# A change to a kernel

A Trainium2 kernel in raw Bass. Each change is traced through the code before it is run; then its result is given, and at the end why.

## The inputs

From the reference program:

~~~python
D_MODEL = 1024
BATCH = 1
SEQ = 256
DEPTH = 1
HEAD_DIM = 64
N_HEADS = D_MODEL // HEAD_DIM
MOBA_HEADS = N_HEADS // 2
DIL_HEADS = N_HEADS - MOBA_HEADS
MOBA_WIDTH = MOBA_HEADS * HEAD_DIM
DIL_WIDTH = DIL_HEADS * HEAD_DIM
MIX_WIDTH = MOBA_WIDTH + DIL_WIDTH
IN_WIDTH = 3 * MIX_WIDTH
MOBA_BLOCK = 256
MOBA_TOPK = 3
MOBA_Q_CHUNK = 32
DIL_PAIRS = ((128, 1), (512, 4), (2048, 16))
DIL_BLOCK = 128
REL_BUCKETS = 32
REL_MAX_EXACT = 16
REL_MAX_DIST = 2048
PEER_HEADS = 8
PEER_N_KEYS = 128
PEER_N_EXPERTS = PEER_N_KEYS * PEER_N_KEYS
PEER_TOPK = 16
PEER_DK = 128
PEER_CHUNK = 128
DEEPNORM_ALPHA = (2 * DEPTH) ** 0.25
DEEPNORM_BETA = (8 * DEPTH) ** -0.25
LN_EPS = 1e-5
NEG_INF = -1e30
kernel_name = "hybrid_moba_dilated_peer_block"
_drawn_inputs = setup_inputs
def setup_inputs(seed: int = 0) -> dict:
    key = jax.random.key(seed)
    ks = jax.random.split(key, 17)
    f32 = jnp.float32
    def nrm(k, shape, s):
        return jax.random.normal(k, shape, f32) * s
    beta = DEEPNORM_BETA
    col_scale = jnp.concatenate([
        jnp.ones((2 * MOBA_WIDTH,), f32), jnp.full((MOBA_WIDTH,), beta, f32),
        jnp.ones((2 * DIL_WIDTH,), f32), jnp.full((DIL_WIDTH,), beta, f32)])
    return {
        "x": nrm(ks[0], (BATCH, SEQ, D_MODEL), 1.0),
        "c": nrm(ks[1], (BATCH, D_MODEL), 1.0),
        "w_ada": nrm(ks[2], (DEPTH, D_MODEL, 6 * D_MODEL), 0.2 * D_MODEL ** -0.5),
        "b_ada": nrm(ks[3], (DEPTH, 6 * D_MODEL), 0.01),
        "w_in": nrm(ks[4], (DEPTH, D_MODEL, IN_WIDTH), D_MODEL ** -0.5) * col_scale,
        "rel_bias": nrm(ks[5], (N_HEADS, REL_BUCKETS), 0.2),
        "gn_moba": 1.0 + nrm(ks[6], (DEPTH, MOBA_WIDTH), 0.02),
        "gn_dil": 1.0 + nrm(ks[7], (DEPTH, DIL_WIDTH), 0.02),
        "w_out": nrm(ks[8], (DEPTH, MIX_WIDTH, D_MODEL), beta * MIX_WIDTH ** -0.5),
        "ln1_g": 1.0 + nrm(ks[9], (DEPTH, D_MODEL), 0.02),
        "ln1_b": nrm(ks[10], (DEPTH, D_MODEL), 0.02),
        "w_q_peer": nrm(ks[11], (DEPTH, D_MODEL, PEER_HEADS * PEER_DK), D_MODEL ** -0.5),
        "sub_keys": nrm(ks[12], (DEPTH, 2, PEER_N_KEYS, PEER_DK // 2), (PEER_DK // 2) ** -0.5),
        "peer_u": nrm(ks[13], (DEPTH, PEER_N_EXPERTS, D_MODEL), beta * D_MODEL ** -0.5),
        "peer_v": nrm(ks[14], (DEPTH, PEER_N_EXPERTS, D_MODEL), beta),
        "ln2_g": 1.0 + nrm(ks[15], (DEPTH, D_MODEL), 0.02),
        "ln2_b": nrm(ks[16], (DEPTH, D_MODEL), 0.02),
    }
def setup_inputs(seed=0):
    import zlib
    import numpy as np
    out = dict(_drawn_inputs(seed))
    spreads = {}
    factors = {'gn_moba': 11.416, 'gn_dil': 12.071, 'ln2_g': 8.351, 'ln2_b': 8.225}
    for name, (base, spread) in spreads.items():
        noise = np.random.default_rng([zlib.crc32(name.encode()), seed]).standard_normal(out[name].shape)
        drawn = base * np.exp(spread * noise) if base else spread * noise
        out[name] = __import__('jax').numpy.asarray(drawn.astype(out[name].dtype))
    for name, factor in factors.items():
        out[name] = (out[name] * factor).astype(out[name].dtype)
    return out
~~~

## The kernel

This version passes the check below. Parts that the changes do not touch are left out, as marked.

~~~python
import math
from contextlib import ExitStack
import numpy as np
import concourse.bass as bass
from concourse import mybir
F32 = mybir.dt.float32
I32 = mybir.dt.int32
U32 = mybir.dt.uint32
ALU = mybir.AluOpType
ACT = mybir.ActivationFunctionType
AX = mybir.AxisListType
P = 128
D = 1024
T = 256
NT = T // P
KC = D // P
HD = 64
NH = 16
CH = 512
BUCKETS = 32
ROW = 384
MASKED = -1e30
ALPHA = 2.0 ** 0.25
EPS = 1e-5
SCALE = HD ** -0.5
PH = 8
NK = 128
TOPK = 16
SLOTS = PH * TOPK
PAIR = 2 * TOPK
TURNS = SLOTS // PAIR
RING = 8
WRING = 4
TAKEN = -3e38
DIAGS = 4
STREAM = [("ada", 0), ("ada", 1), ("ada", 2), ("ada", 3), ("in", 0), ("in", 1), ("ada", 4), ("ada", 5), ("in", 2),
          ("ada", 6), ("in", 3), ("ada", 7), ("in", 4), ("ada", 8), ("ada", 9), ("in", 5), ("ada", 10), ("ada", 11),
          ("out", 0), ("out", 1), ("q", 0), ("q", 1)]
G1, SH2, SC2, G2 = range(4)
UNITS = [(0, 0, 0, 0), (0, 0, 1, 0), (1, 0, 0, 0), (0, 1, 0, 0), (0, 1, 1, 0), (1, 0, 0, 1), (1, 0, 1, 0), (1, 0, 1, 1),
         (1, 1, 0, 0), (1, 1, 0, 1), (1, 1, 1, 0), (1, 1, 1, 1)]
PLAN = (
    [("bias",)] + [("wsum", c) for c in range(4)] + [("modc",), ("qk", 0, 0), ("qk", 0, 1), ("qk", 1, 0), ("qk", 1, 1)]
    + [("wsum", 4), ("wsum", 5)] + [("tflip", j) for j in range(4)]
    + [("modrow", 0), ("modrow", 1), ("S", 0), ("S", 1), ("v", 0, 0), ("wsum", 6), ("Tr", 0), ("Tr", 1), ("modrow", 2),
       ("v", 0, 1), ("PV", 0), ("PV", 1), ("S", 2), ("qk", 2, 0), ("wsum", 7), ("Tr", 2), ("modrow", 3), ("qk", 2, 1),
       ("PV", 2), ("qk", 3, 0), ("wsum", 8), ("modrow", 4), ("qk", 3, 1), ("wsum", 9)]
    + [("tflip", j) for j in range(4, 8)]
    + [("modrow", 5), ("S", 3), ("S", 4), ("v", 1, 0), ("wsum", 10), ("Tr", 3), ("Tr", 4), ("S", 5), ("PV", 3), ("PV", 4),
       ("v", 1, 1), ("modrow", 6), ("ny", 0), ("Tr", 5), ("S", 6), ("yT", 0, 0), ("yT", 0, 1), ("PV", 5), ("Tr", 6), ("S", 7),
       ("wo", 0, 0), ("PV", 6), ("Tr", 7), ("S", 8), ("wsum", 11), ("wo", 0, 1), ("modrow", 7), ("PV", 7), ("ln1a", 0),
       ("Tr", 8), ("S", 9), ("PV", 8), ("rows2",), ("ln1b", 0), ("Tr", 9), ("S", 10), ("PV", 9), ("hT", 0, 0), ("hT", 0, 1),
       ("Tr", 10), ("S", 11), ("q", 0, 0), ("PV", 10), ("Tr", 11), ("s", 0, 0, 0), ("s", 0, 0, 1), ("PV", 11), ("q", 0, 1),
       ("free", 0), ("ny", 1), ("yT", 1, 0), ("yT", 1, 1), ("route", 0), ("wo", 1, 0), ("free", 1), ("wo", 1, 1), ("free", 2),
       ("ln1a", 1), ("q", 0, 2), ("q", 0, 3), ("s", 0, 1, 0), ("s", 0, 1, 1), ("s", 0, 2, 0), ("s", 0, 2, 1), ("s", 0, 3, 0),
       ("s", 0, 3, 1), ("ln1b", 1), ("hT", 1, 0), ("hT", 1, 1), ("dots", 0), ("dots", 1), ("q", 1, 2), ("slots", 0),
       ("slots", 1), ("dots", 2), ("slots", 2), ("dots", 3), ("slots", 3), ("q", 1, 3), ("route", 1), ("q", 1, 0),
       ("q", 1, 1), ("dots", 4), ("slots", 4), ("dots", 5), ("slots", 5)] + [("s", 1, i, z) for i in range(4) for z in range(2)]
# ... lines 59 to 64 left out
CHUNK = {key: n for n, key in enumerate(STREAM)}
STEP_BANKS = 6
NO_FILL = ("ny", "ln1a", "ln1b", "route", "rows2", "madd", "wsum", "free", "dots", "slots")
FILLS = [s for s in PLAN if s[0] not in NO_FILL]
LATE = [("wo", t, n) for t in range(NT) for n in range(2)]
PLACE = {s: (n % STEP_BANKS, n // STEP_BANKS) for n, s in enumerate(s for s in FILLS if s not in LATE)}
PLACE |= {s: (STEP_BANKS + n % 2, n // 2) for n, s in enumerate(LATE)}
def unit_heads(u):
    t, g, par, half = UNITS[u]
    b0, n = (0, 4) if t == 0 else (2 * half, 2)
    return b0, n, 8 * g + 4 * par + b0
class Steps:
    def __init__(self, eng, sem):
        self.eng, self.sem, self.n = eng, sem, 0
    def then(self, ins):
        ins.then_inc(self.sem, 1)
        self.n = self.n + 1
    def settle(self):
        self.eng.wait_ge(self.sem, self.n)
    def settle_here(self, gate):
        self.settle()
        self.eng.sem_inc(gate, 1)
def build(nc, A, out):
    ctx = ExitStack()
    with ctx:
        def sb(name, shape, dt=F32):
            return ctx.enter_context(nc.sbuf_tensor(name, shape, dt))
        def sem(name):
            return ctx.enter_context(nc.semaphore(name))
        ring = sb("ring", [P, RING, 2 * D])
        wring = ring[:].rearrange("p r c -> p (r c)").rearrange("p (w k n) -> p w k n", w=WRING, k=KC)
# ... lines 96 to 99 left out
        hT = hT_yT[:].rearrange("p (k t) -> p k t", k=KC)
# ... lines 101 to 103 left out
        QT = QT_h2T[:].rearrange("p (b t) -> p b t", b=KC)
        h2T = QT_h2T[:].rearrange("p (t k c) -> p t k c", t=NT, k=KC)
        KT_qT = sb("KT_qT", [P, KC * T])
        KT = KT_qT[:].rearrange("p (b t) -> p b t", b=KC)
# ... lines 108 to 118 left out
        acc = sb("acc", [P, 4, CH])
# ... lines 120 to 123 left out
        onehot = probT[0:BUCKETS, 0, 0:ROW]
        maskrow = probT[0:NH, 1, 0:ROW]
        biasrow = prob[0:NH, 0, 0:ROW]
        relT = sb("relT", [BUCKETS, NH])
        consts = sb("consts", [P, 2 * P + TOPK])
        ident, flip, iota = consts[:, 0:P], consts[:, P:2 * P], consts[:, 2 * P:2 * P + TOPK]
        ones = sb("ones", [P, P])
        zeros = sb("zeros", [P, P])
        cin = sb("cin", [P, KC])
        ctanh = sb("ctanh", [P, KC])
        cact = sb("cact", [P, KC])
        badac = sb("badac", [P, 2 * KC])
        modc = sb("modc", [P, 2 * KC])
# ... lines 137 to 153 left out
        pij = sb("pij", [P, 2, TOPK], U32)
        eq = acc[:, 3, :].rearrange("p (z k n) -> p z k n", z=2, k=TOPK)
        eij = sb("eij", [P, 2, TOPK])
        esum = sb("esum", [P, TOPK])
        bdiff = sb("bdiff", [P, TOPK])
        bexp = sb("bexp", [P, TOPK])
        bsum = sb("bsum", [P, 2])
        e_all = sb("e_all", [P, NT * SLOTS], I32)
        g_all = sb("g_all", [P, NT * SLOTS])
        pre = sb("pre", [P, PAIR])
        gel = sb("gel", [P, PAIR])
        idx = sb("idx", [P, 2, TOPK], I32)
        bank = [ctx.enter_context(nc.psum_tensor(f"bank{i}", [P, CH], F32))[:] for i in range(STEP_BANKS)]
        fsum = ctx.enter_context(nc.psum_tensor("fsum", [P, 2, CH], F32))
        bank += [fsum[:, 0, :], fsum[:, 1, :]]
        bank_full = [sem(f"bank_full{i}") for i in range(len(bank))]
        bank_free = [sem(f"bank_free{i}") for i in range(len(bank))]
        w_in = [sem(f"w_in{i}") for i in range(WRING)]
        c_in, bias_in, xT_in, consts_in, x_in, rows_in, ln_in, gnsk_in = (sem(n) for n in (
            "c_in", "bias_in", "xT_in", "consts_in", "x_in", "rows_in", "ln_in", "gnsk_in"))
        wq_in = {"high": sem("wq_high_in"), "low": sem("wq_low_in")}
        biasrow_out, hankel_in = sem("biasrow_out"), sem("hankel_in")
        tanh_ready, cact_ready, hT_ready = sem("tanh_ready"), sem("cact_ready"), sem("hT_ready")
        acc_ready = sem("acc_ready")
        negmax_ready, exp_ready = sem("negmax_ready"), sem("exp_ready")
        sq_ready, y_normed = sem("sq_ready"), sem("y_normed")
        mean_ready, std_ready = sem("mean_ready"), sem("std_ready")
        normed_ready, x1_ready, h2_ready, rows2_ready = sem("normed_ready"), sem("x1_ready"), sem("h2_ready"), sem("rows2_ready")
        set_ready = sem("set_ready")
        dve_step, act_step, pool_step = sem("dve_step"), sem("act_step"), sem("pool_step")
        dve_gate, pool_gate = sem("dve_gate"), sem("pool_gate")
        best_ready, bexp_ready, e_ready = sem("best_ready"), sem("bexp_ready"), sem("e_ready")
        idx_staged = sem("idx_staged")
        slot_in = [sem(f"slot_in{i}") for i in range(RING)]
        slot_free = sem("slot_free")
        dots_ready, gelu_ready, diag_ready = sem("dots_ready"), sem("gelu_ready"), sem("diag_ready")
        f_ready, f_taken, out_ready, out_done = sem("f_ready"), sem("f_taken"), sem("out_ready"), sem("out_done")
        def filled(eng, step):
            b, n = PLACE[step]
            eng.wait_ge(bank_full[b], n + 1)
            return bank[b]
        def freed(step):
            return bank_free[PLACE[step][0]]
        def settle_bank(eng, step):
            b, n = PLACE[step]
            eng.wait_ge(bank_free[b], n + 1)
        def chunk(eng, key):
            n = CHUNK[key]
            eng.wait_ge(w_in[n % WRING], 16 * (n // WRING + 1))
            return wring[:, n % WRING]
        def query_weights(eng, t, i):
            if t == 0 and i < 2:
                return lambda k, w=chunk(eng, ("q", 0)): w[:, k, :]
            part = "low" if i < 2 else "high"
            eng.wait_ge(wq_in[part], 32)
            w = [half.rearrange("p (k n) -> p k n", n=CH) for half in halves[part]]
            return lambda k: w[k // (KC // 2)][:, k % (KC // 2), :]
        def chunk_used(eng, key):
            m, c = key
            if m == "ada":
                eng.wait_ge(acc_ready, c + 1)
            elif m == "in":
                filled(eng, (("qk", 0, 1), ("qk", 1, 1), ("v", 0, 1), ("qk", 2, 1), ("qk", 3, 1), ("v", 1, 1))[c])
            else:
                raise ValueError("nothing follows this chunk")
        block = ctx.enter_context(nc.Block())
        @block.sync
        def _(sp):
            sp.dma_start(cin[:], A["c"]).then_inc(c_in, 16)
            sp.dma_start(badac[:], A["b_ada_c"]).then_inc(c_in, 16)
            for name, dst in (("relT", relT[:]), ("onehot", onehot), ("maskrow", maskrow)):
                sp.dma_start(dst, A[name]).then_inc(bias_in, 16)
            sp.dma_start(consts[:], A["consts"]).then_inc(consts_in, 16)
            def load(n):
                if n >= WRING:
                    chunk_used(sp, STREAM[n - WRING])
                sp.dma_start(wring[:, n % WRING], A["w"][n].rearrange("p (k n) -> p k n", k=KC)).then_inc(w_in[n % WRING], 16)
            load(0)
            load(1)
            load(2)
            load(3)
            sp.dma_start(xT, A["xT"].rearrange("p (k t) -> p k t", k=KC)).then_inc(xT_in, 16)
            load(4)
            load(5)
            settle_bank(sp, ("bias",))
            sp.dma_start(A["scratch"], biasrow).then_inc(biasrow_out, 16)
            sp.wait_ge(biasrow_out, 16)
            shifts = bass.AP(A["scratch"].tensor, 0, [[1, P], [ROW, NH], [1, T]])
            sp.dma_start(hankel, shifts).then_inc(hankel_in, 16)
            for n in range(WRING + 2, len(STREAM) - 1):
                load(n)
                if n == 7:
                    sp.dma_start(mod[:].rearrange("p r c -> p (r c)"), A["b_ada_r"].broadcast_to([P, 4 * D])).then_inc(rows_in, 16)
                if n == 8:
                    sp.dma_start(x[:], A["x"].rearrange("(t p) c -> p t c", p=P)).then_inc(x_in, 16)
                    sp.dma_start(gn[:], A["gn"]).then_inc(gnsk_in, 16)
                    sp.dma_start(skT[:], A["skT"]).then_inc(gnsk_in, 16)
                if n == 13:
                    sp.dma_start(lnw[:].rearrange("p r c -> p (r c)"), A["ln"].broadcast_to([P, 4 * D])).then_inc(ln_in, 16)
            def load_half(part, z):
                n = CHUNK[("q", 1 if part == "high" else 0)]
                sp.dma_start(halves[part][z], A["w"][n, :, 2 * D * z:2 * D * z + 2 * D]).then_inc(wq_in[part], 16)
            settle_bank(sp, ("S", len(UNITS) - 1))
            load_half("high", 0)
            filled(sp, ("yT", 1, 0))
            filled(sp, ("yT", 1, 1))
            load_half("high", 1)
            filled(sp, ("PV", len(UNITS) - 1))
            load_half("low", 0)
            filled(sp, ("wo", 1, 1))
            load_half("low", 1)
            for t in range(NT):
                sp.wait_ge(out_ready, t + 1)
                sp.dma_start(out[0, P * t:P * t + P, :], V_x1[:, t, :]).then_inc(out_done, 16)
            sp.wait_ge(out_done, 16 * NT)
        @block.tensor
        def _(pe):
            def open_bank(step):
                b, n = PLACE[step]
                if n:
                    pe.wait_ge(bank_free[b], n)
                return bank[b], bank_full[b]
            def product(dst, lhs, rhs, n=KC):
                for k in range(n):
                    last = nc.tensor.matmul(dst, lhs(k), rhs(k), start=(k == 0), stop=(k == n - 1))
                return last
            def slot(turn, s, opens=False):
                if opens:
                    for step in LATE[-2:]:
                        settle_bank(pe, step)
                pe.wait_ge(diag_ready, turn * PAIR + (s + 1))
                for n in range(2):
                    last = nc.tensor.matmul(fsum[:, n, :], diag[:, s % DIAGS, :],
                                            ring[:, s % RING, D + CH * n:D + CH * n + CH], start=opens, stop=False)
                last.then_inc(slot_free, 1)
            for step in PLAN:
                kind = step[0]
                if kind == "slots":
                    for s in (2 * step[1], 2 * step[1] + 1):
                        slot(0, s, opens=(s == 0))
                if kind in NO_FILL:
                    continue
                dst, full = open_bank(step)
                if kind == "bias":
                    pe.wait_ge(bias_in, 48)
                    nc.tensor.matmul(dst[0:NH, 0:ROW], relT[:], onehot, start=True, stop=True).then_inc(full, 1)
                elif kind == "modc":
                    pe.wait_ge(set_ready, 1)
                    for c in range(4):
                        pe.wait_ge(acc_ready, c + 1)
                        for j in range(4):
                            last = nc.tensor.matmul(dst[:, 4 * c + j:4 * c + j + 1], acc[:, c, P * j:P * j + P],
                                                    ones[:, 0:1], start=True, stop=True)
                    last.then_inc(full, 1)
                elif kind == "qk":
                    c, i = step[1:]
                    key = ("in", (0, 1, 3, 4)[c])
                    w = chunk(pe, key)
                    pe.wait_ge(hT_ready, 1)
                    for j in range(2):
                        last = product(dst[:, T * j:T * j + T], lambda k: w[:, k, P * (2 * i + j):P * (2 * i + j) + P],
                                       lambda k: hT[:, k, :])
                    last.then_inc(full, 1)
                elif kind == "v":
                    g, t = step[1:]
                    w = chunk(pe, ("in", 2 + 3 * g))
                    product(dst[:], lambda k: hT[:, k, P * t:P * t + P], lambda k: w[:, k, :]).then_inc(full, 1)
                elif kind == "tflip":
                    pe.wait_ge(consts_in, 16)
                    pe.wait_ge(hankel_in, 16)
                    nc.tensor.matmul(dst[:], flip, H_s[:, CH * step[1]:CH * step[1] + CH], start=True, stop=True).then_inc(full, 1)
                elif kind == "modrow":
                    pe.wait_ge(set_ready, 1)
                    pe.wait_ge(acc_ready, step[1] + 5)
                    nc.tensor.matmul(dst[:], ones[:], acc[:, step[1] % 4, :], start=True, stop=True).then_inc(full, 1)
                elif kind == "S":
                    t, g, par, half = UNITS[step[1]]
                    b0, n, _ = unit_heads(step[1])
                    for i in range(2):
# ... lines 333 to 336 left out
                    for j in range(n):
                        last = nc.tensor.matmul(dst[:, keys * j:keys * j + keys], QT[r, 4 * g + b0 + j, P * t:P * t + P],
                                                KT[r, 4 * g + b0 + j, 0:keys], start=True, stop=True)
                    last.then_inc(full, 1)
                elif kind == "Tr":
                    pe.wait_ge(exp_ready, step[1] + 1)
                    pe.wait_ge(consts_in, 16)
                    for j in range(4):
                        last = nc.tensor.transpose(dst[:, P * j:P * j + P], prob[:, step[1] % 2, P * j:P * j + P], ident)
                    last.then_inc(full, 1)
                elif kind == "PV":
                    t, g, par, half = UNITS[step[1]]
# ... lines 349 to 352 left out
                    for j in range(n):
                        c = D // 2 * g + P * (b0 + j) + HD * par
                        for kt in range(t + 1):
                            at = P * ((t + 1) * j + kt)
                            last = nc.tensor.matmul(dst[:, HD * j:HD * j + HD], probT[:, step[1] % 2, at:at + P],
                                                    V_x1[:, kt, c:c + HD], start=(kt == 0), stop=(kt == t))
                    last.then_inc(full, 1)
                elif kind == "yT":
                    t, g = step[1:]
                    pe.wait_ge(y_normed, 2 * t + 2)
                    for j in range(4):
                        last = nc.tensor.transpose(dst[:, P * j:P * j + P], y[:, t, P * (4 * g + j):P * (4 * g + j) + P], ident)
                    last.then_inc(full, 1)
                elif kind == "wo":
                    t, n = step[1:]
                    w = chunk(pe, ("out", n))
                    settle_bank(pe, ("yT", t, 0))
                    settle_bank(pe, ("yT", t, 1))
                    product(dst[:], lambda k: yT[:, t, k, :], lambda k: w[:, k, :]).then_inc(full, 1)
                elif kind == "hT":
                    t, i = step[1:]
                    pe.wait_ge(h2_ready, t + 1)
                    for j in range(4):
                        last = nc.tensor.transpose(dst[:, P * j:P * j + P], h2[:, t, P * (4 * i + j):P * (4 * i + j) + P], ident)
                    last.then_inc(full, 1)
                elif kind == "q":
                    t, i = step[1:]
# ... lines 380 to 382 left out
                    for j in range(2):
                        c = P * (2 * (i % 2) + j)
                        last = product(dst[:, P * j:P * j + P], lambda k: w(k)[:, c:c + P], lambda k: h2T[:, t, k, :])
                    last.then_inc(full, 1)
                elif kind == "s":
                    t, i, z = step[1:]
                    pe.wait_ge(gnsk_in, 32)
                    settle_bank(pe, ("q", t, i))
                    r = slice(HD * z, HD * z + HD)
                    for j in range(2):
                        last = nc.tensor.matmul(dst[:, P * j:P * j + P], qT[r, t, 2 * i + j, :], skT[r, :], start=True, stop=True)
                    last.then_inc(full, 1)
            for t in range(NT):
                if t:
                    pe.wait_ge(f_taken, 2 * t)
                    for n in range(2):
                        nc.tensor.matmul(fsum[:, n, :], zeros[:], prob[:, 0, :], start=True, stop=False)
                with pe.Fori(TURNS * t if t else 1, TURNS * (t + 1)) as turn:
                    for s in range(PAIR):
                        slot(turn, s)
                for n in range(2):
                    last = nc.tensor.matmul(fsum[:, n, 0:1], zeros[:], prob[:, 0, 0:1], start=False, stop=True)
                last.then_inc(f_ready, 1)
        @block.scalar
        def _(act):
            own = Steps(act, act_step)
            act.wait_ge(set_ready, 1)
            act.wait_ge(c_in, 32)
            nc.scalar.activation(ctanh[:], cin[:], ACT.Tanh, scale=0.5).then_inc(tanh_ready, 1)
            def route_exp(head):
                act.wait_ge(best_ready, head + 1)
                nc.scalar.activation(bexp[:], bdiff[:], ACT.Exp, accum_out=bsum[:, 0:1]).then_inc(bexp_ready, 1)
            def gelus(turn, p0, p1):
                for p in range(p0, p1):
                    act.wait_ge(dots_ready, turn * (PAIR // 2) + (p + 1))
                    nc.scalar.activation(gel[:, 2 * p:2 * p + 2], pre[:, 2 * p:2 * p + 2], ACT.Gelu).then_inc(gelu_ready, 1)
            def load_sqrt():
                own.settle()
                own.then(nc.scalar.activation(spare[:], epsc[:], ACT.Sqrt))
            def evacuate(step, dst, src):
                nc.scalar.copy(dst, src).then_inc(freed(step), 1)
            def deviation(i, z):
                load_sqrt()
                act.wait_ge(mean_ready, i + 1)
                own.settle()
                own.then(nc.scalar.activation(junk[:], z, ACT.Square, bias=lnst[:, i, 2:3], accum_out=lnst[:, i, 3:4]))
                own.settle()
                nc.scalar.activation(lnst[:, i, 4:5], lnst[:, i, 3:4], ACT.Sqrt, bias=epsc[:], scale=1.0 / D).then_inc(std_ready, 1)
            for step in PLAN:
                kind = step[0]
# ... lines 433 to 442 left out
                elif kind == "S":
                    t = UNITS[step[1]][0]
                    _, n, _ = unit_heads(step[1])
                    keys = P * (t + 1)
                    act.wait_ge(negmax_ready, step[1] + 1)
                    for j in range(n):
                        part = prob[:, step[1] % 2, keys * j:keys * j + keys]
                        last = nc.scalar.activation(part, part, ACT.Exp, bias=negmax[:, step[1], j:j + 1],
                                                    accum_out=psum_p[:, step[1], j:j + 1])
                    last.then_inc(exp_ready, 1)
                elif kind == "Tr":
                    if step[1] >= 2:
                        b, n = PLACE[("PV", step[1] - 2)]
                        act.wait_ge(bank_full[b], n + 1)
                    evacuate(step, probT[:, step[1] % 2, :], filled(act, step)[:])
                elif kind == "ny":
# ... lines 459 to 483 left out
                elif kind == "free":
                    if step[1] == 0:
                        act.wait_ge(acc_ready, 12)
                        filled(act, ("q", 0, 1))
                        act.sem_inc(slot_free, RING // 2)
# ... lines 489 to 493 left out
            def turn_body(turn, routes):
                gelus(turn, 0, 2)
                if routes:
                    route_exp(2 * turn + 2)
                gelus(turn, 2, 8)
                if routes:
                    route_exp(2 * turn + 3)
                gelus(turn, 8, 16)
            with act.Fori(1, TURNS) as turn:
                turn_body(turn, True)
            deviation(NT, V_x1[:, 0, :])
            with act.Fori(TURNS, NT * TURNS - 1) as turn:
                turn_body(turn, True)
            turn_body(NT * TURNS - 1, False)
            deviation(NT + 1, V_x1[:, 1, :])
        @block.vector
        def _(dve):
            own = Steps(dve, dve_step)
            nc.vector.memset(ones[:], 1.0)
            nc.vector.memset(zeros[:], 0.0)
            nc.vector.memset(epsc[:], EPS).then_inc(set_ready, 1)
            def normalise(i, gate, f, res, z):
                for n in range(2):
                    src, ready, taken = f[n]
                    own.settle()
                    dve.wait_ge(*ready)
                    nc.vector.tensor_tensor(acc[:, n, :], src, gate[:, CH * n:CH * n + CH], ALU.mult).then_inc(taken[0], 1)
                    dve.wait_ge(*taken)
                    own.then(nc.vector.scalar_tensor_tensor(z[:, CH * n:CH * n + CH], res[:, CH * n:CH * n + CH], ALPHA,
                                                            acc[:, n, :], ALU.mult, ALU.add, accum_out=lnst[:, i, n:n + 1]))
                own.settle()
                nc.vector.tensor_scalar(lnst[:, i, 2:3], lnst[:, i, 0:1], lnst[:, i, 1:2], -1.0 / D,
                                        ALU.add, ALU.mult).then_inc(mean_ready, 1)
            def centre(i, z):
                dve.wait_ge(std_ready, i + 1)
                own.then(nc.vector.reciprocal(lnst[:, i, 5:6], lnst[:, i, 4:5]))
                own.settle()
                return nc.vector.tensor_scalar(z, z, lnst[:, i, 2:3], lnst[:, i, 5:6], ALU.add, ALU.mult)
            def dots(turn, t, p0, p1):
                for p in range(p0, p1):
                    for s in (2 * p, 2 * p + 1):
                        r = s % RING
                        dve.wait_ge(slot_in[r], turn * (16 * PAIR // RING) + 16 * (s // RING + 1))
                        last = nc.vector.tensor_tensor_reduce(ring[:, r, 0:D], ring[:, r, 0:D], h2[:, t, :], 1.0, 0.0,
                                                              ALU.mult, ALU.add, pre[:, s:s + 1])
                    last.then_inc(dots_ready, 1)
                    dve.wait_ge(gelu_ready, turn * (PAIR // 2) + (p + 1))
                    for s in (2 * p, 2 * p + 1):
                        dve.wait_ge(slot_free, turn * PAIR + (RING + s - DIAGS + 1))
                        nc.vector.tensor_scalar(diag[:, s % DIAGS, :], ident, gel[:, s:s + 1],
                                                g_all[:, bass.ds(turn * PAIR + s, 1)], ALU.mult, ALU.mult).then_inc(diag_ready, 1)
            def route(turn, both, h):
                def settle():
                    own.settle_here(dve_gate)
# ... lines 548 to 587 left out
                settle()
                own.then(nc.vector.scalar_tensor_tensor(esum[:], eij[:, 0, :], float(NK), eij[:, 1, :], ALU.mult, ALU.add))
                settle()
                at = turn * PAIR + TOPK * h
                here = bass.ds(at, TOPK)
                nc.vector.tensor_copy(e_all[:, here], esum[:]).then_inc(e_ready, 1)
                dve.wait_ge(bexp_ready, turn * 2 + (h + 1))
                own.then(nc.vector.reciprocal(bsum[:, 1:2], bsum[:, 0:1]))
                settle()
                own.then(nc.vector.tensor_scalar(g_all[:, here], bexp[:], bsum[:, 1:2], None, ALU.mult))
                settle()
            for step in PLAN:
                kind = step[0]
                if kind == "bias":
                    dve.wait_ge(bias_in, 48)
                    src = filled(dve, step)
                    nc.vector.tensor_tensor(biasrow, src[0:NH, 0:ROW], maskrow, ALU.add).then_inc(freed(step), 1)
                    dve.wait_ge(tanh_ready, 1)
                    own.then(nc.vector.tensor_scalar(ctanh[:], ctanh[:], 1.0, 0.5, ALU.add, ALU.mult))
                    own.settle()
                    nc.vector.tensor_tensor(cact[:], ctanh[:], cin[:], ALU.mult).then_inc(cact_ready, 1)
                elif kind == "modc":
                    src = filled(dve, step)
                    nc.vector.tensor_tensor(modc[:], src[:, 0:2 * KC], badac[:], ALU.add).then_inc(freed(step), 1)
                    settle_bank(dve, step)
                    own.then(nc.vector.tensor_scalar(modc[:, KC:], modc[:, KC:], 1.0, None, ALU.add))
                    own.settle()
                    dve.wait_ge(xT_in, 16)
                    for k in range(KC):
                        last = nc.vector.tensor_scalar(hT[:, k, :], xT[:, k, :], modc[:, KC + k:KC + k + 1], modc[:, k:k + 1],
                                                       ALU.mult, ALU.add)
                    last.then_inc(hT_ready, 1)
                elif kind == "wsum":
                    c = step[1]
                    w = chunk(dve, ("ada", c))
                    if c >= 4:
                        filled(dve, ("modc",) if c < 8 else ("modrow", c - 8))
                    dve.wait_ge(cact_ready, 1)
                    part = acc[:, c % 4, :]
                    own.then(nc.vector.tensor_scalar(part, w[:, 0, :], cact[:, 0:1], None, ALU.mult))
                    for k in range(1, KC):
                        own.settle()
                        ins = nc.vector.scalar_tensor_tensor(part, w[:, k, :], cact[:, k:k + 1], part, ALU.mult, ALU.add)
                        if k < KC - 1:
                            own.then(ins)
                    ins.then_inc(acc_ready, 1)
                elif kind == "madd":
                    m = step[1]
                    dve.wait_ge(rows_in, 16)
                    src = filled(dve, ("modrow", m))
                    part = mod[:, m // 2, CH * (m % 2):CH * (m % 2) + CH]
                    one = 0.0 if m // 2 == SH2 else 1.0
                    nc.vector.scalar_tensor_tensor(part, src[:], one, part, ALU.add, ALU.add).then_inc(freed(("modrow", m)), 1)
                elif kind == "S":
                    u = step[1]
                    t, g, par, half = UNITS[u]
                    b0, n, j0 = unit_heads(u)
                    keys = P * (t + 1)
# ... lines 646 to 654 left out
                    nc.vector.scalar_tensor_tensor(view, src[:].rearrange("p (j k) -> p j k", j=n), SCALE,
                                                   toep[:, j0:j0 + n, P * (1 - t):T], ALU.mult, ALU.add).then_inc(freed(step), 1)
                    settle_bank(dve, step)
                    nc.vector.tensor_reduce(negmax[:, u, 0:n], view, AX.X, ALU.max, negate=True).then_inc(negmax_ready, 1)
                elif kind == "PV":
                    u = step[1]
# ... lines 661 to 667 left out
                    nc.vector.tensor_tensor(dst, src[:, 0:HD * n].rearrange("p (j c) -> p j c", j=n),
                                            prec[:, u, 0:n].unsqueeze(2).broadcast_to([P, n, HD]), ALU.mult).then_inc(freed(step), 1)
                elif kind == "ny":
                    t = step[1]
# ... lines 672 to 674 left out
                    for g in range(2):
                        half = y[:, t, CH * g:CH * g + CH]
                        nc.vector.tensor_scalar(half, half, ystat[:, t, 2, g:g + 1], None, ALU.mult).then_inc(y_normed, 1)
                elif kind == "yT":
                    t, g = step[1:]
                    dve.wait_ge(gnsk_in, 32)
                    src = filled(dve, step)
                    nc.vector.tensor_tensor(yT[:, t, 4 * g:4 * g + 4, :], src[:].rearrange("p (j c) -> p j c", j=4),
                                            gn[:, 4 * g:4 * g + 4].unsqueeze(2).broadcast_to([P, 4, P]),
                                            ALU.mult).then_inc(freed(step), 1)
                elif kind == "ln1a":
                    t = step[1]
                    dve.wait_ge(x_in, 16)
                    f = [(bank[PLACE[("wo", t, n)][0]][:], (bank_full[PLACE[("wo", t, n)][0]], PLACE[("wo", t, n)][1] + 1),
                          (bank_free[PLACE[("wo", t, n)][0]], PLACE[("wo", t, n)][1] + 1)) for n in range(2)]
                    normalise(t, mod[:, G1, :], f, x[:, t, :], x[:, t, :])
                elif kind == "ln1b":
# ... lines 692 to 696 left out
                    own.settle()
                    nc.vector.tensor_tensor(h2[:, t, :], h2[:, t, :], mod[:, SH2, :], ALU.add).then_inc(h2_ready, 1)
                    dve.wait_ge(h2_ready, t + 1)
                    if t:
# ... lines 701 to 703 left out
                elif kind == "route":
                    head = step[1]
                    dve.wait_ge(consts_in, 16)
                    for z in range(2):
                        settle_bank(dve, ("s", 0, head // 2, z))
# ... lines 709 to 718 left out
            def turn_body(turn, t, routes):
                dots(turn, t, 0, 2)
                if routes:
                    route(turn + 1, scores_of(2 * turn + 2), 0)
                dots(turn, t, 2, 8)
                if routes:
                    route(turn + 1, scores_of(2 * turn + 3), 1)
                dots(turn, t, 8, 16)
            flat = H_s[:].rearrange("p (g z n) -> p g z n", z=2, n=NK)
            def scores_of(head):
                return flat[:, bass.ds(head, 1)].rearrange("p g z n -> p (g z) n")
            def ln2(t):
                f = [(fsum[:, n, :], (f_ready, t + 1), (f_taken, 2 * t + n + 1)) for n in range(2)]
                normalise(NT + t, mod[:, G2, :], f, V_x1[:, t, :], V_x1[:, t, :])
                own.then(centre(NT + t, V_x1[:, t, :]))
                own.settle()
                own.then(nc.vector.tensor_tensor(V_x1[:, t, :], V_x1[:, t, :], lnw[:, 2, :], ALU.mult))
                own.settle()
                nc.vector.tensor_tensor(V_x1[:, t, :], V_x1[:, t, :], lnw[:, 3, :], ALU.add).then_inc(out_ready, 1)
            with dve.Fori(1, TURNS) as turn:
                own.n = turn * (2 * route_steps) + base
# ... lines 740 to 751 left out
        def _(pool):
            own = Steps(pool, pool_step)
            pool.wait_ge(ln_in, 16)
            for m in range(2, 6):
                settle_bank(pool, ("modrow", m))
            filled(pool, ("tflip", 7))
            own.then(nc.gpsimd.tensor_tensor(H_s[:, 0:D], lnw[:, 1, :], mod[:, SC2, :], ALU.mult))
            own.settle()
            own.then(nc.gpsimd.tensor_tensor(mod[:, SH2, :], mod[:, SH2, :], H_s[:, 0:D], ALU.add))
            own.then(nc.gpsimd.tensor_tensor(mod[:, SC2, :], mod[:, SC2, :], lnw[:, 0, :], ALU.mult))
            own.settle()
            pool.sem_inc(rows2_ready, 1)
            pool.wait_ge(normed_ready, 1)
            filled(pool, ("PV", len(UNITS) - 1))
            own.then(nc.gpsimd.tensor_tensor(V_x1[:, 0, :], x[:, 0, :], lnw[:, 0, :], ALU.mult))
            own.settle()
            nc.gpsimd.tensor_tensor(V_x1[:, 0, :], V_x1[:, 0, :], lnw[:, 1, :], ALU.add).then_inc(x1_ready, 1)
            with pool.Fori(0, NT * TURNS) as turn:
                for h in range(2):
                    pool.wait_ge(e_ready, turn * 2 + (h + 1))
                    pool.sem_inc(pool_gate, 1)
                    nc.gpsimd.tensor_copy(idx[:, h, :], e_all[:, bass.ds(turn * PAIR + TOPK * h, TOPK)]).then_inc(idx_staged, 1)
                    pool.wait_ge(idx_staged, turn * 2 + (h + 1))
                    pool.sem_inc(pool_gate, 1)
                    for k in range(TOPK):
                        s = TOPK * h + k
                        r = s % RING
                        pool.wait_ge(slot_free, turn * PAIR + (s + 1))
                        pool.sem_inc(pool_gate, 1)
                        nc.gpsimd.indirect_dma_start(ring[:, r, :], None, A["experts"],
                                                     bass.IndirectOffsetOnAxis(ap=idx[:, h, k:k + 1], axis=0)).then_inc(slot_in[r], 16)
def shape_constants():
    dist = (T - 1) - np.arange(ROW)
    n = np.maximum(dist, 1).astype(np.float32)
    large = BUCKETS // 2 + (np.log(n / 16) / math.log(2048 / 16) * 16).astype(np.int32)
    bucket = np.where(dist < 16, np.maximum(dist, 0), np.minimum(large, BUCKETS - 1))
    onehot = ((np.arange(BUCKETS)[:, None] == bucket) & (dist >= 0)).astype(np.float32)
    times = sum(((dist % d == 0) & (dist >= 0) & (dist <= w)).astype(np.int32) for w, d in ((128, 1), (512, 4), (2048, 16)))
    moba = np.where(dist >= 0, 0.0, MASKED)
    dil = np.where(times > 0, np.log(np.maximum(times, 1)), MASKED)
    maskrow = np.concatenate([np.tile(moba, (NH // 2, 1)), np.tile(dil, (NH // 2, 1))]).astype(np.float32)
    consts = np.concatenate([np.eye(P), np.eye(P)[::-1], np.tile(np.arange(TOPK), (P, 1))], 1).astype(np.float32)
    return onehot, maskrow, consts
def kernel(**inputs):
# ... lines 796 to 798 left out
    def columns(v):
        return v.reshape(-1, P).T
    def chunks(w):
        return w.reshape(KC, P, -1, CH).transpose(2, 1, 0, 3).reshape(-1, P, KC * CH)
    w = {"ada": chunks(a["w_ada"][0]), "in": chunks(a["w_in"][0]), "out": chunks(a["w_out"][0]), "q": chunks(a["w_q_peer"][0])}
    order = [8 * g + 2 * b + par for g in range(2) for par in range(2) for b in range(4)]
    onehot, maskrow, consts = shape_constants()
# ... lines 806 to 820 left out
    feeds, A = {}, {}
    for name, v in arrays.items():
        v = np.ascontiguousarray(v)
        feeds[f"in_{name}"] = v
        A[name] = nc.dram_tensor(f"in_{name}", v.shape, mybir.dt.from_np(v.dtype), kind="ExternalInput").ap()
    A["scratch"] = nc.dram_tensor("scratch", (NH, ROW), F32, kind="Internal").ap()
    out = nc.dram_tensor("out_x", (1, T, D), F32, kind="ExternalOutput").ap()
# ... lines 828 to 831 left out
~~~

## The check

Each version is built for the chip and then run in the instruction-level simulator with its race detector on. The run must end, and the outputs must be finite and agree with the reference within bounds. A version can fail by a data race, a semaphore race, a deadlock, NaN or inf, wrong values, a read of memory that it has not written, or a refusal by the build. The simulator fills memory that was never written with NaN and refuses most reads of bytes that still belong to an earlier tile. The race detector takes semaphore waits and drains, with what follows from them, as order. Queue order serves between TensorE's matmuls and transposes, except in the row-tile case below; on another engine it does not order a compute instruction's write after an earlier compute instruction's read, whatever the distance. It also counts as data races, when nothing orders them, two engines on one PSUM bank and 32-partition quadrant, reads included; two matmuls from different row tiles of one tiling mode into one bank and quadrant; and two Pool instructions in which different Q7 cores both read or both write the same 16 partitions, the cores being counted from each operand's start partition. A wait on an engine's compute instruction covers its earlier compute instructions. Most reads of SBUF or PSUM bytes last written under another tensor's name are refused, padding included.

## Change 1, to the kernel above

~~~diff
--- before.py
+++ after.py
@@ -33,6 +33,7 @@
 WRING = 4
 TAKEN = -3e38
 DIAGS = 4
+DVE_K = 6
 STREAM = [("ada", 0), ("ada", 1), ("ada", 2), ("ada", 3), ("in", 0), ("in", 1), ("ada", 4), ("ada", 5), ("in", 2),
           ("ada", 6), ("in", 3), ("ada", 7), ("in", 4), ("ada", 8), ("ada", 9), ("in", 5), ("ada", 10), ("ada", 11),
           ("out", 0), ("out", 1), ("q", 0), ("q", 1)]
@@ -40,7 +41,7 @@
 UNITS = [(0, 0, 0, 0), (0, 0, 1, 0), (1, 0, 0, 0), (0, 1, 0, 0), (0, 1, 1, 0), (1, 0, 0, 1), (1, 0, 1, 0), (1, 0, 1, 1),
          (1, 1, 0, 0), (1, 1, 0, 1), (1, 1, 1, 0), (1, 1, 1, 1)]
 PLAN = (
-    [("bias",)] + [("wsum", c) for c in range(4)] + [("modc",), ("qk", 0, 0), ("qk", 0, 1), ("qk", 1, 0), ("qk", 1, 1)]
+    [("wsum", 0), ("bias",), ("wsum", 1), ("wsum", 2), ("wsum", 3), ("modc",), ("qk", 0, 0), ("qk", 0, 1), ("qk", 1, 0), ("qk", 1, 1)]
     + [("wsum", 4), ("wsum", 5)] + [("tflip", j) for j in range(4)]
     + [("modrow", 0), ("modrow", 1), ("S", 0), ("S", 1), ("v", 0, 0), ("wsum", 6), ("Tr", 0), ("Tr", 1), ("modrow", 2),
        ("v", 0, 1), ("PV", 0), ("PV", 1), ("S", 2), ("qk", 2, 0), ("wsum", 7), ("Tr", 2), ("modrow", 3), ("qk", 2, 1),
@@ -168,13 +169,14 @@
         bank += [fsum[:, 0, :], fsum[:, 1, :]]
         bank_full = [sem(f"bank_full{i}") for i in range(len(bank))]
         bank_free = [sem(f"bank_free{i}") for i in range(len(bank))]
-        w_in = [sem(f"w_in{i}") for i in range(WRING)]
-        c_in, bias_in, xT_in, consts_in, x_in, rows_in, ln_in, gnsk_in = (sem(n) for n in (
-            "c_in", "bias_in", "xT_in", "consts_in", "x_in", "rows_in", "ln_in", "gnsk_in"))
+        w_in = [[sem(f"w_in{i}_{z}") for z in range(2)] for i in range(WRING)]
+        c_in, badac_in, bias_in, xT_in, consts_in, x_in, rows_in, ln_in, gnsk_in = (sem(n) for n in (
+            "c_in", "badac_in", "bias_in", "xT_in", "consts_in", "x_in", "rows_in", "ln_in", "gnsk_in"))
         wq_in = {"high": sem("wq_high_in"), "low": sem("wq_low_in")}
         biasrow_out, hankel_in = sem("biasrow_out"), sem("hankel_in")
         tanh_ready, cact_ready, hT_ready = sem("tanh_ready"), sem("cact_ready"), sem("hT_ready")
         acc_ready = sem("acc_ready")
+        modc_part = sem("modc_part")
         negmax_ready, exp_ready = sem("negmax_ready"), sem("exp_ready")
         sq_ready, y_normed = sem("sq_ready"), sem("y_normed")
         mean_ready, std_ready = sem("mean_ready"), sem("std_ready")
@@ -197,9 +199,12 @@
         def settle_bank(eng, step):
             b, n = PLACE[step]
             eng.wait_ge(bank_free[b], n + 1)
+        def arrived(eng, n, z):
+            eng.wait_ge(w_in[n % WRING][z], 16 * (n // WRING + 1))
         def chunk(eng, key):
             n = CHUNK[key]
-            eng.wait_ge(w_in[n % WRING], 16 * (n // WRING + 1))
+            arrived(eng, n, 0)
+            arrived(eng, n, 1)
             return wring[:, n % WRING]
         def query_weights(eng, t, i):
             if t == 0 and i < 2:
@@ -212,6 +217,8 @@
             m, c = key
             if m == "ada":
                 eng.wait_ge(acc_ready, c + 1)
+                if c < 4:
+                    eng.wait_ge(modc_part, c + 1)
             elif m == "in":
                 filled(eng, (("qk", 0, 1), ("qk", 1, 1), ("v", 0, 1), ("qk", 2, 1), ("qk", 3, 1), ("v", 1, 1))[c])
             else:
@@ -220,16 +227,19 @@
         @block.sync
         def _(sp):
             sp.dma_start(cin[:], A["c"]).then_inc(c_in, 16)
-            sp.dma_start(badac[:], A["b_ada_c"]).then_inc(c_in, 16)
-            for name, dst in (("relT", relT[:]), ("onehot", onehot), ("maskrow", maskrow)):
-                sp.dma_start(dst, A[name]).then_inc(bias_in, 16)
-            sp.dma_start(consts[:], A["consts"]).then_inc(consts_in, 16)
             def load(n):
                 if n >= WRING:
                     chunk_used(sp, STREAM[n - WRING])
-                sp.dma_start(wring[:, n % WRING], A["w"][n].rearrange("p (k n) -> p k n", k=KC)).then_inc(w_in[n % WRING], 16)
+                src = A["w"][n].rearrange("p (k n) -> p k n", k=KC)
+                for z in range(2):
+                    half = slice(KC // 2 * z, KC // 2 * (z + 1))
+                    sp.dma_start(wring[:, n % WRING, half], src[:, half]).then_inc(w_in[n % WRING][z], 16)
             load(0)
+            sp.dma_start(badac[:], A["b_ada_c"]).then_inc(badac_in, 16)
+            for name, dst in (("relT", relT[:]), ("onehot", onehot), ("maskrow", maskrow)):
+                sp.dma_start(dst, A[name]).then_inc(bias_in, 16)
             load(1)
+            sp.dma_start(consts[:], A["consts"]).then_inc(consts_in, 16)
             load(2)
             load(3)
             sp.dma_start(xT, A["xT"].rearrange("p (k t) -> p k t", k=KC)).then_inc(xT_in, 16)
@@ -299,20 +309,31 @@
                     nc.tensor.matmul(dst[0:NH, 0:ROW], relT[:], onehot, start=True, stop=True).then_inc(full, 1)
                 elif kind == "modc":
                     pe.wait_ge(set_ready, 1)
+                    pe.wait_ge(cact_ready, 1)
                     for c in range(4):
-                        pe.wait_ge(acc_ready, c + 1)
+                        w = chunk(pe, ("ada", c))
                         for j in range(4):
-                            last = nc.tensor.matmul(dst[:, 4 * c + j:4 * c + j + 1], acc[:, c, P * j:P * j + P],
-                                                    ones[:, 0:1], start=True, stop=True)
+                            part, to = slice(P * j, P * j + P), dst[:, 4 * c + j:4 * c + j + 1]
+                            for k in range(DVE_K, KC):
+                                last = nc.tensor.matmul(to, w[:, k, part], cact[:, k:k + 1], start=(k == DVE_K), stop=False)
+                            if j == 0:
+                                pe.wait_ge(acc_ready, c + 1)
+                            last = nc.tensor.matmul(to, acc[:, c, part], ones[:, 0:1], start=False, stop=True)
+                        if c < 3:
+                            last.then_inc(modc_part, 1)
                     last.then_inc(full, 1)
                 elif kind == "qk":
                     c, i = step[1:]
                     key = ("in", (0, 1, 3, 4)[c])
-                    w = chunk(pe, key)
+                    n = CHUNK[key]
+                    w = wring[:, n % WRING]
                     pe.wait_ge(hT_ready, 1)
                     for j in range(2):
-                        last = product(dst[:, T * j:T * j + T], lambda k: w[:, k, P * (2 * i + j):P * (2 * i + j) + P],
-                                       lambda k: hT[:, k, :])
+                        for k in range(KC):
+                            if j == 0 and k % (KC // 2) == 0:
+                                arrived(pe, n, 2 * k // KC)
+                            last = nc.tensor.matmul(dst[:, T * j:T * j + T], w[:, k, P * (2 * i + j):P * (2 * i + j) + P],
+                                                    hT[:, k, :], start=(k == 0), stop=(k == KC - 1))
                     last.then_inc(full, 1)
                 elif kind == "v":
                     g, t = step[1:]
@@ -407,7 +428,7 @@
         def _(act):
             own = Steps(act, act_step)
             act.wait_ge(set_ready, 1)
-            act.wait_ge(c_in, 32)
+            act.wait_ge(c_in, 16)
             nc.scalar.activation(ctanh[:], cin[:], ACT.Tanh, scale=0.5).then_inc(tanh_ready, 1)
             def route_exp(head):
                 act.wait_ge(best_ready, head + 1)
@@ -512,6 +533,10 @@
             nc.vector.memset(ones[:], 1.0)
             nc.vector.memset(zeros[:], 0.0)
             nc.vector.memset(epsc[:], EPS).then_inc(set_ready, 1)
+            dve.wait_ge(tanh_ready, 1)
+            own.then(nc.vector.tensor_scalar(ctanh[:], ctanh[:], 1.0, 0.5, ALU.add, ALU.mult))
+            own.settle()
+            nc.vector.tensor_tensor(cact[:], ctanh[:], cin[:], ALU.mult).then_inc(cact_ready, 1)
             def normalise(i, gate, f, res, z):
                 for n in range(2):
                     src, ready, taken = f[n]
@@ -602,11 +627,8 @@
                     dve.wait_ge(bias_in, 48)
                     src = filled(dve, step)
                     nc.vector.tensor_tensor(biasrow, src[0:NH, 0:ROW], maskrow, ALU.add).then_inc(freed(step), 1)
-                    dve.wait_ge(tanh_ready, 1)
-                    own.then(nc.vector.tensor_scalar(ctanh[:], ctanh[:], 1.0, 0.5, ALU.add, ALU.mult))
-                    own.settle()
-                    nc.vector.tensor_tensor(cact[:], ctanh[:], cin[:], ALU.mult).then_inc(cact_ready, 1)
                 elif kind == "modc":
+                    dve.wait_ge(badac_in, 16)
                     src = filled(dve, step)
                     nc.vector.tensor_tensor(modc[:], src[:, 0:2 * KC], badac[:], ALU.add).then_inc(freed(step), 1)
                     settle_bank(dve, step)
@@ -619,16 +641,21 @@
                     last.then_inc(hT_ready, 1)
                 elif kind == "wsum":
                     c = step[1]
-                    w = chunk(dve, ("ada", c))
+                    n = CHUNK[("ada", c)]
+                    w = wring[:, n % WRING]
+                    arrived(dve, n, 0)
                     if c >= 4:
                         filled(dve, ("modc",) if c < 8 else ("modrow", c - 8))
                     dve.wait_ge(cact_ready, 1)
                     part = acc[:, c % 4, :]
                     own.then(nc.vector.tensor_scalar(part, w[:, 0, :], cact[:, 0:1], None, ALU.mult))
-                    for k in range(1, KC):
+                    share = DVE_K if c < 4 else KC
+                    for k in range(1, share):
+                        if k == KC // 2:
+                            arrived(dve, n, 1)
                         own.settle()
                         ins = nc.vector.scalar_tensor_tensor(part, w[:, k, :], cact[:, k:k + 1], part, ALU.mult, ALU.add)
-                        if k < KC - 1:
+                        if k < share - 1:
                             own.then(ins)
                     ins.then_inc(acc_ready, 1)
                 elif kind == "madd":
~~~

### Trace

1. The hunks in order:
 - `DVE_K = 6` is added.
 - PLAN head: `("wsum", 0)` now precedes `("bias",)`.
 - Semaphores: `w_in` becomes 4 x 2, `badac_in` is split from `c_in`, and `modc_part` is new.
 - `arrived` waits on one half of a chunk; `chunk` waits on both.
 - `chunk_used` for "ada" with `c < 4` also waits `modc_part >= c + 1`.
 - SP block: each chunk is loaded as two DMAs over k 0..3 and k 4..7; the small loads move between load(0) and load(2).
 - PE `modc`: two matmuls on `wring` and `cact` plus one on `acc` per column, with an increment of `modc_part`. PE `qk`: half waits inside the k loop.
 - ACT: `c_in` threshold becomes 16.
 - DVE: the `cact` computation moves ahead of PLAN, `badac_in` is awaited in `modc`, and `wsum` sums k 0..5 for c < 4 with half waits.

2. Does the PLAN change move banks? `FILLS` drops wsum, so `("bias",)` stays fill 0 (bank 0, use 0) and `("modc",)` stays fill 1 (bank 1, use 0). All of `PLACE` is unchanged. ACT's PLAN branches are partly in the left-out part, but nothing changed there.

3. Is the moved `cact` code ordered? ACT waits `c_in` 16, and only one DMA now increments `c_in`. It then runs Tanh and increments `tanh_ready`. DVE waits `tanh_ready` 1, writes `ctanh`, settles on `dve_step`, and writes `cact` with `cact_ready`. DVE's read of `cin` follows from the chain c_in to tanh_ready. PE takes `pe.wait_ge(cact_ready, 1)` before reading `cact`. `set_ready` is raised before DVE waits on ACT, so there is no cycle. The removed waits in the bias branch all reappear in the new place.

4. Is `badac` covered? `dve.wait_ge(badac_in, 16)` precedes the only printed read in `modc`, and one DMA feeds it. Closed.

5. Arithmetic of `modc`, c = 0, j = 0. DVE leaves acc[:,0,:] = sum over k 0..5 of w*cact. At k = 5, `k < share - 1` is false, so that instruction carries `acc_ready`. PE does k = 6 with start, k = 7 without, then acc times ones without start. Operands are [128,128] and [128,1], giving [128,1] in PSUM, which is legal. The start at the next column clears the bits of the whole 2 KiB bank, but not data (the Trainium skill on PSUM), and the previous column's group is already finished. TensorE's PSUM writes land in issue order. The last column, c = 3, j = 3, is column 15 and `dst[:, 0:16]` is complete. Values are right.

6. Half waits. In `wsum`, k = 0 follows `arrived(dve, n, 0)` and k = 4 follows `arrived(dve, n, 1)`. With share 6 the loop does reach k = 4, so both halves are awaited. In `qk`, j = 0 gives `2 * k // KC` = 0 at k = 0 and 1 at k = 4; j = 1 comes later on the same engine. Each half semaphore has one DMA in flight per threshold: 16, 32 and so on. The reload of a slot follows `acc_ready` or `bank_full`, which lie behind these waits.

7. Is PE's new read of `wring` protected against reload? PE now reads slots 0..3 for ada 0..3. SP's load(n) calls `chunk_used(sp, STREAM[n - WRING])`, and for those keys it runs `eng.wait_ge(modc_part, c + 1)`. Thresholds per load:
 - load(4): STREAM[0] = ("ada", 0), modc_part >= 1
 - load(5): STREAM[1] = ("ada", 1), modc_part >= 2
 - load(6): STREAM[2] = ("ada", 2), modc_part >= 3
 - load(7): STREAM[3] = ("ada", 3), modc_part >= 4

8. Does `modc_part` reach 4? The producer is `if c < 3: last.then_inc(modc_part, 1)`, inside `for c in range(4)`. Trips c = 0, 1, 2 increment it, for a total of 3. Trip c = 3 skips it; the last matmul carries only `last.then_inc(full, 1)`, on bank_full[1]. `modc` occurs once in PLAN. The semaphore is created by this diff, and the diff shows no other increment, so left-out unchanged lines cannot name it. The maximum is 3, so the wait for 4 is never met.

9. Is that wait really executed? The loop `for n in range(WRING + 2, len(STREAM) - 1)` runs n = 6..20, so n = 7 is its second trip. `chunk_used` tests `c < 4`, and c = 3 satisfies it. Before it, `acc_ready >= 4` is met by wsum 3. Then SP stops for good.

10. Does everything before that point proceed? Loads 0..3, the bias tables, `consts` and `xT` are issued without new waits. DVE finishes wsum 0. PE finishes bias, and DVE adds the mask. wsum 1..3 run, PE does `modc` trips 0..3, and SP passes load(4), load(5), `settle_bank(sp, ("bias",))`, the scratch and hankel DMAs, and load(6). DVE computes `modc` and `hT`; PE does qk 0 and 1 from chunks 4 and 5.

11. Who starves? Chunk 7 is ("ada", 5). DVE completes wsum 4 from chunk 6, then waits in `arrived(dve, 7, 0)` for w_in[3][0] >= 32, while it stays at 16. PE can pass the tflips and modrow 0, then waits `acc_ready >= 6` for modrow 1. `rows_in`, issued after load(7), never comes either, nor do x, ln, the later weights or the output. SP never gets to `out_ready`, and no engine breaks the stop.

12. Could a race be reported earlier? DVE's wsum 4 rewrites acc[:,0,:] only after `filled(dve, ("modc",))`, the completion of PE's last modc matmul. load(4) rewrites slot 0 after DVE (`acc_ready` 1) and PE (`modc_part` 1). Slots 1 and 2 are the same with 2 and 3. The two half DMAs write disjoint k ranges. Bank 1 is read by DVE only after full. Nothing open remains before load(7).

13. Left-out counters: `base` and `route_steps` are not printed, and `own.n` changes by the shorter wsum sums. They act only in the later turn loops, beyond the stop, so they do not matter here.

14. Weighing: the one fault found is certain on every schedule. SP waits for `modc_part` 4 while the printed increments total 3, so load(7) never issues and DVE, PE and the output all wait. No earlier fault shows in the changed lines. The forecast is a deadlock in the early weight stream.

Verdict before the run: it deadlocks (chance of passing: 2 in 100).

### Result

The version deadlocked.

~~~text
DeadlockException: Deadlock detected!
simulate(): machine quiescent with 22 timeline(s) still parked — deadlock:
  The program has branches, so an instruction said to be still to come may never run.
  Core 0: SP is stuck at I-85 (DMACopy, kernel.py:236): modc_part (Sem141) is 3 and must be >= 4. Everything found on this core that adds to it has run; PE I-195 (Matmult, kernel.py:
~~~

## Trying a fix

Step 8 found it: Sem141 `modc_part` stops at 3 while SP at I-85 needs 4 for load(7); the message is cut after PE I-195. A repair needs a completion signal for trip 3. Its last matmul already raises `bank_full` of `modc`, so `chunk_used` can await that.

~~~diff
--- before.py
+++ after.py
@@ -218,6 +218,8 @@
             if m == "ada":
                 eng.wait_ge(acc_ready, c + 1)
-                if c < 4:
+                if c < 3:
                     eng.wait_ge(modc_part, c + 1)
+                elif c == 3:
+                    filled(eng, ("modc",))
             elif m == "in":
                 filled(eng, (("qk", 0, 1), ("qk", 1, 1), ("v", 0, 1), ("qk", 2, 1), ("qk", 3, 1), ("v", 1, 1))[c])
~~~

SP now waits for `bank_full[1]` at 1, raised by the last `modc` matmul after all PE reads of slot 3, so load(7) issues safely. Later increments of that semaphore come from PE after the counted one. The remaining risk is what the stop hid: the shorter DVE step count entering `base` in left-out lines, likely taken from `own.n`, and the half-chunk waits later in the stream. Neither shows a fault in print. Chance of passing: 88 in 100.

The patched version passed the check.

The run passed, so it confirms that the patch cures the fault and that the check finds no other failure behind the stop; the patched version was not run on a chip. For c == 3, `filled(eng, ("modc",))` waits on an increment raised by the same matmul that should have counted, so it adds no order beyond the need and gives up nothing of the change. The forecast's remark that `base` likely comes from `own.n` is a guess at left-out lines.

## Why change 1 failed

The deciding rule is plain counting in the code: a threshold above the sum of all increments is never met. A chip would be harmed too, since the semaphore cannot reach 4 there either and the execute would time out (not run). Before the change PE did not read `wring` in `modc`, so `acc_ready` alone protected the slots while they held the "ada" chunks.

The trace in hindsight. The forecast was right. Step 8 decided it by counting the increments, and step 9 showed that the wait is executed. Step 13 set aside the left-out `base` and `route_steps`, and the patched version, which differs only in `chunk_used`, settles that doubt. The same pass settles the half waits of step 6, the arithmetic of step 5 and the race question of step 12, as far as the simulator goes. The trace named no second fault.

To carry over. When a change adds a semaphore, compare the highest threshold awaited with the total of its increments up to that wait. Where a trip of a loop leaves its increment out, the wait for that trip must be on a signal that does come.
